# A change to a kernel

A Trainium2 kernel in raw Bass. Each change is traced through the code before it is run; then its result is given, and at the end why.

## The inputs

From the reference program:

~~~python
D_MODEL = 2048
BATCH = 1
SEQ = 256
DEPTH = 1
DN_HEADS = 16
DN_DK = 128
DN_DV = 128
DN_CONV = 4
DN_CHUNK = 64
DN_QK = DN_HEADS * DN_DK
DN_V = DN_HEADS * DN_DV
DA_HEADS = 16
DA_HEAD_DIM = 64
DA_V_DIM = 2 * DA_HEAD_DIM
DA_QK = DA_HEADS * 2 * DA_HEAD_DIM
DA_V = DA_HEADS * DA_V_DIM
Q_BLOCK = 128
D_FF = -(-8 * D_MODEL // (3 * 256)) * 256
DEEPNORM_ALPHA = (2 * DEPTH) ** 0.25
DEEPNORM_BETA = (8 * DEPTH) ** -0.25
LN_EPS = 1e-5
RMS_EPS = 1e-6
IN_SIZES = (DN_QK, DN_QK, DN_V, DN_V, DN_HEADS, DN_HEADS, DA_QK, DA_QK, DA_V, D_MODEL, D_MODEL)
D_IN = sum(IN_SIZES)
kernel_name = 'hybrid_gdn_diffattn_alibi_deepnorm'
_drawn_inputs = setup_inputs
def setup_inputs(seed: int = 0) -> dict:
    key = jax.random.key(seed)
    ks = jax.random.split(key, 16)
    f32 = jnp.float32
    bounds = _partition_bounds()
    def dense(k, shape, fan_in, gain=1.0):
        return jax.random.normal(k, shape, f32) * (gain * fan_in ** -0.5)
    col_scale = np.ones((D_IN,), np.float32)
    col_scale[bounds[2]:bounds[3]] = DEEPNORM_BETA
    col_scale[bounds[8]:bounds[9]] = DEEPNORM_BETA
    x = jax.random.normal(ks[0], (BATCH, SEQ, D_MODEL), f32)
    w_in = dense(ks[1], (DEPTH, D_MODEL, D_IN), D_MODEL) * jnp.asarray(col_scale)
    conv_w = dense(ks[2], (DEPTH, DN_CONV, 2 * DN_QK + DN_V), DN_CONV)
    a_log = jnp.log(jax.random.uniform(ks[3], (DEPTH, DN_HEADS), f32, 1.0, 16.0))
    dt = jnp.exp(jax.random.uniform(ks[4], (DEPTH, DN_HEADS), f32, math.log(1e-3), math.log(1e-1)))
    dt_bias = dt + jnp.log(-jnp.expm1(-dt))
    dn_norm_w = 1.0 + 0.02 * jax.random.normal(ks[5], (DEPTH, DN_DV), f32)
    da_lambda = 0.1 * jax.random.normal(ks[6], (DEPTH, 4, DA_HEAD_DIM), f32)
    da_norm_w = 1.0 + 0.02 * jax.random.normal(ks[7], (DEPTH, DA_V_DIM), f32)
    w_branch_a = dense(ks[8], (DEPTH, DN_V, D_MODEL), DN_V, DEEPNORM_BETA)
    w_branch_b = dense(ks[9], (DEPTH, DA_V, D_MODEL), DA_V, DEEPNORM_BETA)
    w_out = dense(ks[10], (DEPTH, D_MODEL, D_MODEL), D_MODEL, DEEPNORM_BETA)
    ln_g = 1.0 + 0.02 * jax.random.normal(ks[11], (DEPTH, 2, D_MODEL), f32)
    ln_b = 0.02 * jax.random.normal(ks[12], (DEPTH, 2, D_MODEL), f32)
    w_gate = dense(ks[13], (DEPTH, D_MODEL, D_FF), D_MODEL, DEEPNORM_BETA)
    w_up = dense(ks[14], (DEPTH, D_MODEL, D_FF), D_MODEL, DEEPNORM_BETA)
    w_down = dense(ks[15], (DEPTH, D_FF, D_MODEL), D_FF, DEEPNORM_BETA)
    return {'x': x, 'w_in': w_in, 'conv_w': conv_w, 'a_log': a_log, 'dt_bias': dt_bias,
            'dn_norm_w': dn_norm_w, 'da_lambda': da_lambda, 'da_norm_w': da_norm_w,
            'w_branch_a': w_branch_a, 'w_branch_b': w_branch_b, 'w_out': w_out,
            'ln_g': ln_g, 'ln_b': ln_b, 'w_gate': w_gate, 'w_up': w_up, 'w_down': w_down}
def setup_inputs(seed=0):
    import zlib
    import numpy as np
    out = dict(_drawn_inputs(seed))
    spreads = {}
    factors = {'a_log': 3.048, 'dn_norm_w': 8.0, 'da_lambda': 3.354, 'da_norm_w': 8.0}
    for name, (base, spread) in spreads.items():
        noise = np.random.default_rng([zlib.crc32(name.encode()), seed]).standard_normal(out[name].shape)
        drawn = base * np.exp(spread * noise) if base else spread * noise
        out[name] = __import__('jax').numpy.asarray(drawn.astype(out[name].dtype))
    for name, factor in factors.items():
        out[name] = (out[name] * factor).astype(out[name].dtype)
    return out
~~~

## The kernel

This version passes the check below. Parts that the changes do not touch are left out, as marked.

~~~python
import math
from contextlib import ExitStack
import numpy as np
import concourse.bass as bass
from concourse import mybir
F32 = mybir.dt.float32
I32 = mybir.dt.int32
F32R = mybir.dt.float32r
ALU = mybir.AluOpType
ACT = mybir.ActivationFunctionType
X = mybir.AxisListType.X
P = 128
D = 2048
SEQ = 256
TOK = SEQ // P
KC = D // P
HEADS = 16
HB = 4
NB = HEADS // HB
CH = 64
CONV = 4
D_FF = -(-8 * D // (3 * 256)) * 256
NG = 512
TK = 2
# ... lines 25 to 34 left out
TPG = KC // TK
RING = 4
AHEAD = 3
ALPHA = 2.0 ** 0.25
LAMBDA_INIT = 0.8 - 0.6 * math.exp(0.0)
LN_EPS = 1e-5
RMS_EPS = 1e-6
FG = D_FF // NG
PIECES = [(0, 4), (4, 8), (8, FG)]
BODY = 4 * TPG
N_DN, N_DA = 0, NB * BODY
N_GB = N_DA + NB * BODY
N_BR = N_GB + BODY
N_OUT = N_BR + 2 * BODY
N_FFN = N_OUT + BODY
# ... lines 50 to 64 left out
SC = {"beta": (0, 8), "g": (8, 16), "eg": (16, 24), "tail": (24, 32)}
# ... lines 66 to 68 left out
def build(nc, xT, xrow, weights, w_ab, consts, early, params, lam_in, ln_in, out):
    ctx = ExitStack()
    def sb(name, shape, dt=F32):
        return ctx.enter_context(nc.sbuf_tensor(name, shape, dt))
    def sem(name):
        return ctx.enter_context(nc.semaphore(name))
    with ctx:
        act_x = sb("act_x", [P, 2, KC, SEQ], F32R)
        act_a = sb("act_a", [P, 2, KC, SEQ], F32R)
        dn = ExitStack()
        def tmp(name, shape):
            return dn.enter_context(nc.sbuf_tensor(name, shape, F32))
# ... lines 81 to 95 left out
        act_b = sb("act_b", [P, 2, KC, SEQ], F32R)
        gates = sb("gates", [P, 2, TOK, D])
        y = gates[:, 0]
        lnp = gates[:, 1]
        raw = sb("raw", [P, RING, TK, NG])
        whi = sb("whi", [P, RING, TK, NG], F32R)
        wlo = sb("wlo", [P, RING, TK, NG], F32R)
# ... lines 103 to 107 left out
        sm = sb("sm", [P, 72])
# ... lines 109 to 113 left out
        lnst = sb("lnst", [P, TOK, 4, 6])
        lnmv = sb("lnmv", [P, TOK, 2])
# ... lines 116 to 122 left out
        pg = [[ctx.enter_context(nc.psum_tensor(f"pg{a}{t}", [P, NG], F32)) for t in range(TOK)] for a in range(2)]
        B = [ctx.enter_context(nc.psum_tensor(f"B{i}", [P, NG], F32)) for i in range(4)]
# ... lines 125 to 130 left out
        ident = c("ident")
        B4 = [b[:, :].rearrange("p (h d) -> p h d", h=HB) for b in B]
# ... lines 133 to 140 left out
        def flat(ap):
            return ap.rearrange("p a b -> p (a b)")
        def units(buf):
            return buf[:, :, :, :].rearrange("p t h d -> p (t h) d")
        xt4 = [cT[:, 0], cT[:, 1], cT[:, 2], flat(units(vn)).rearrange("p (h s) -> p h s", h=HB)]
        xres = [b[:, :, :].rearrange("p h s -> p (h s)").rearrange("p (t n) -> p t n", t=TOK) for b in (qT, kT)]
        w_first = flat(AT[:, :, :])[:, 0:NG].rearrange("p (k c) -> p k c", c=2 * HEADS)
        w_ab2 = act_a[:, 0, 0:4, :].rearrange("p a b -> p (a b)").rearrange("p (k c) -> p k c", c=4 * HEADS)
        warm = flat(TTf[:, :, :])
        def xt(a, b):
# ... lines 151 to 156 stand in the diff
        tile_used = sem("tile_used")
        evac = [sem("evac_even"), sem("evac_odd")]
        xt_full = [sem(f"xt_full{i}") for i in range(len(XP))]
        half_full = [sem(f"half_full{i}") for i in range(HALVED)]
        ab_full = sem("ab_full")
        first_hi = sem("first_hi")
        first_lo = sem("first_lo")
        zeros = sem("zeros")
        const_full = sem("const_full")
        ln_full = sem("ln_full")
        xres_full = [sem("xres_full0"), sem("xres_full1")]
        xres_used = sem("xres_used")
        out_full = sem("out_full")
# ... lines 170 to 176 stand in the diff
            pe_z dve_vn pe_so act_s act_o0 pe_ks dve_r pe_o1 dve_o1 pe_qtok act_osq act_sqq
            dve_oh pe_oT act_oT dve_oT
            pe_qkT act_qkT pe_s dve_s1 dve_mx act_exp dve_pd pe_pT act_pT pe_pv act_oss dve_oh2 pe_oT2
            act_oT2 dve_oT2 dve_m pe_mT act_mT dve_mT dve_qs pool_rs dve_ss pool_rinv pool_chain conv_chain build_chain scan_chain da_chain""".split()
        N = {n: sem(n) for n in once + counted}
        class Chain:
            def __init__(self, eng, sm_, base=0):
                self.eng, self.sem, self.base, self.n = eng, sm_, base, 0
            def __call__(self, ins):
                self.n += 1
                ins.then_inc(self.sem, 1)
                self.eng.wait_ge(self.sem, self.base + self.n)
        def hi(buf, k, n, t0=0, t1=SEQ):
            return buf[:, 0, bass.ds(k, n), t0:t1]
        def lo(buf, k, n, t0=0, t1=SEQ):
# ... lines 192 to 214 left out
        def _(sp):
# ... lines 216 to 218 left out
            def w_in(i):
                if i < HALVED:
                    sp.dma_start(raw[:, i, 0], weights[i][:, 0:NG]).then_inc(half_full[i], 16)
                    sp.dma_start(raw[:, i, 1], weights[i][:, NG:2 * NG]).then_inc(raw_full[i], 16)
                else:
                    sp.dma_start(raw[:, i].rearrange("p k n -> p (k n)"), weights[i]).then_inc(raw_full[i], 16)
# ... lines 225 to 235 left out
            def later(m):
                for r in range(RING):
                    sp.wait_ge(hi_done, RING * m + r - RING + 1)
                    sp.wait_ge(lo_done, RING * m + r - RING + 1)
                    sp.dma_start(raw[:, r].rearrange("p k n -> p (k n)"),
                                 weights[bass.ds(RING * m + r, 1)].rearrange("o p n -> (o p) n")
                                 ).then_inc(raw_full[r], 16)
# ... lines 243 to 246 left out
            for g in range(2):
                sp.dma_start(xres[g], xrow[g]).then_inc(xres_full[g], 16)
            for i in range(6):
# ... lines 250 to 252 left out
                if 1 <= i < 5:
                    a = slice((i - 1) * NG, i * NG)
                    sp.dma_start(lnp[:, :, a], ln_in[0, :, :, a]).then_inc(ln_full, 16)
                if i in (3, 5):
                    g = (i + 1) // 2
                    sp.wait_ge(xres_used, g - 1)
                    sp.dma_start(xres[g % 2], xrow[g]).then_inc(xres_full[g % 2], 16)
            at = out_m + 6
            with sp.Fori(at, total // RING) as m:
                later(m)
# ... lines 263 to 269 stand in the diff
            sp.wait_ge(out_full, 16 * 8)
        @block.tensor
        def _(pe):
            def mm(o, l, r, start=True, stop=True):
                return nc.tensor.matmul(o, l, r, start=start, stop=stop)
            def gemm_tile(n, q, a, k0, pair, last):
                r = q % RING
                if isinstance(n, int) and n < HALVED:
                    pe.wait_ge(first_hi, n + 1)
                    pe.wait_ge(first_lo, n + 1)
                else:
                    pe.wait_ge(hi_done, n + 1)
                    pe.wait_ge(lo_done, n + 1)
                for k in range(TK):
                    if isinstance(n, int) and n < HALVED and k == 1:
                        pe.wait_ge(hi_done, n + 1)
                        pe.wait_ge(lo_done, n + 1)
                    for t in range(TOK):
                        xh = a[:, 0, k0 + k, t * P:(t + 1) * P]
                        xl = a[:, 1, k0 + k, t * P:(t + 1) * P]
                        first = k0 + k == 0
                        mm(pg[pair][t][:, :], xh, whi[:, r, k, :], first, False)
# ... lines 292 to 297 stand in the diff
                        pe.wait_ge(N["act_ab2"], 1)
                        pe.wait_ge(N["dve_ab2"], 1)
                    for k in range(8 * (s - 2), 8 * (s - 1)):
                        if k in (8, 12):
                            pe.wait_ge(x_hi, k // 4 + 2)
                            pe.wait_ge(x_lo, k // 4 + 2)
                        for f in range(2):
                            last = mm(B[0][0:4 * HEADS, 0:SEQ], w_ab2[:, k, :], act_x[:, f, k, :],
# ... lines 306 to 315 left out
                if s == 8:
                    pe.wait_ge(N["dve_pro"], 1)
                    mm(B[2][:, 0:32], c("same"), g_all[:, :])
                    mm(B[2][:, 32:64], c("after"), g_all[:, :]).then_inc(N["pe_sc0"], 1)
# ... lines 320 to 326 left out
            def turn_conv(j, kind, half):
                pe.wait_ge(evac[[0, 1, 0][kind]], 2 * j + [1, 1, 2][kind])
# ... lines 329 to 474 left out
            def da_turn(j, which, half, e, first):
# ... lines 476 to 478 left out
                pe.wait_ge(N["dve_oT2"], 1 + HB * j - (1 if which == 0 and not first else 0))
# ... lines 480 to 519 left out
            def turn_rows(cnt):
                pe.wait_ge(N["dve_m"], 1 + cnt + 1)
                pe.wait_ge(N["dve_mT"], 1 + cnt)
                for t in range(TOK):
                    for i in range(4):
                        last = nc.tensor.transpose(B4[t][:, i, :], hraw[:, t, i * P:(i + 1) * P], ident)
                last.then_inc(N["pe_mT"], 1)
            def body(n, g, a, mixes=(), before=None):
                for i in range(4):
                    pair = i % 2
                    pe.wait_ge(evac[pair], g + i // 2)
                    for q in range(TPG):
                        s = i * TPG + q
                        if before:
                            before(s)
                        gemm_tile(n + s, s, a, TK * q, pair, q == TPG - 1)
                        for mix in mixes:
                            mix(s)
# ... lines 538 to 544 left out
            def da_turns(j, s, first):
                for which, slots in enumerate(DA_TURN_FIRST if first else DA_TURN):
                    if s in slots:
                        g = which if first else which + 1
                        da_turn(j, which, slots.index(s), (g % 2, 2 * NB + 2 * j + g // 2 + 1), first)
            body(N_DA, 2 * NB, act_x, [lambda s: dn_scan(NB - 1, s, True), lambda s: da_turns(0, s, True)])
            with pe.Fori(1, NB) as j:
# ... lines 552 to 568 stand in the diff
            pe.wait_ge(N["dve_oT2"], 1 + HEADS)
            g0 = 4 * NB + 2
            pair_of_groups(N_BR, g0, (act_a, act_b), None)
            with pe.Fori(1, NB) as j:
                pair_of_groups(N_BR + 2 * TPG * j, g0 + j, (act_a, act_b), lambda: turn_rows(j - 1))
# ... lines 574 to 590 stand in the diff
            def down(piece, n, g, tiles, buf, cnt, place):
# ... lines 592 to 597 stand in the diff
                        gemm_tile(n + tiles * i + q, tiles * i + q, buf, TK * q, i % 2, q == tiles - 1)
                        if i == 0 and q == 1:
                            turn_rows(cnt - 1)
            ffn_walk(pe, up, down)
        @block.scalar
        def _(act):
            def copy(o, i, scale=1.0):
                return nc.scalar.activation(o, i, ACT.Copy, scale=scale)
            def split(n, s):
                if isinstance(n, int) and n + s + AHEAD >= N_TILES:
                    return
                rounds, r = divmod(s + AHEAD, RING)
# ... lines 610 to 615 stand in the diff
                copy(act_x[:, 0, a:b, :], xt(a, b)).then_inc(x_hi, 1)
            def w_in(i):
                if i < HALVED:
                    act.wait_ge(half_full[i], 16)
                    copy(whi[:, i, 0], raw[:, i, 0]).then_inc(first_hi, 1)
                    act.wait_ge(raw_full[i], 16)
                    copy(whi[:, i, 1], raw[:, i, 1]).then_inc(hi_done, 1)
                else:
                    act.wait_ge(raw_full[i], 16)
                    copy(whi[:, i], raw[:, i]).then_inc(hi_done, 1)
# ... lines 626 to 631 left out
            copy(w_ab2[:, :, 0:2 * HEADS], w_first).then_inc(N["act_ab2"], 1)
# ... lines 633 to 660 left out
            def rows_out(pair, dst, func=ACT.Copy):
                for t in range(TOK):
                    last = nc.scalar.activation(dst(t), pg[pair][t][:, :], func)
                last.then_inc(evac[pair], 1)
            def dn_evac(n, i, j):
                act.wait_ge(tile_used, n)
# ... lines 667 to 672 left out
            def dn_conv(j, s):
                for kind, slots in enumerate(CONV_SLOTS):
                    if s in slots:
# ... lines 676 to 680 left out
                        for i in range(2):
                            h = 2 * half + i
                            last = nc.scalar.activation(cT[:, kind, h, :], B[0][:, i * SEQ:(i + 1) * SEQ], ACT.Copy,
                                                        scale=cw[:, kind, h, CONV - 1:CONV])
# ... lines 685 to 724 left out
            def body(n, evac_fn, mixes=()):
                for s in range(BODY):
                    split(n, s)
                    for mix in mixes:
                        mix(s)
                    if s % TPG == TPG - 1:
                        evac_fn(n + s + 1, s // TPG)
# ... lines 732 to 760 left out
            def da_mix(j, s):
                for h, s0 in enumerate(HEAD_SLOTS):
                    if s == s0 + 1:
                        act.wait_ge(N["dve_mx"], 1 + HB * j + h + 1)
                        for r, (a, b) in enumerate([(0, P), (P, 3 * P)]):
                            for m in range(2):
                                i = 2 * r + m
                                last = nc.scalar.activation(pr[:, m, a:b], pr[:, m, a:b], ACT.Exp,
                                                            bias=sm[:, 28 + i:29 + i], accum_out=sm[:, 32 + i:33 + i])
                        last.then_inc(N["act_exp"], 1)
                for h, s0 in enumerate(HEAD_SLOTS):
                    if s == s0 + 4:
                        act.wait_ge(N["pe_pT"], 1 + HB * j + h + 1)
                        act.wait_ge(N["pe_pv"], 1 + HB * j + h)
                        copy(pT[:, :], B[3][:, 0:3 * P]).then_inc(N["act_pT"], 1)
# ... lines 776 to 781 left out
                    if s == s0 + 7:
                        act.wait_ge(N["pe_oT2"], 1 + HB * j + h + 1)
                        copy(hi(act_b, HB * j + h, 1), B[0][:, 0:SEQ].unsqueeze(1)).then_inc(N["act_oT2"], 1)
# ... lines 785 to 789 left out
            def gb_evac(n, i):
                act.wait_ge(tile_used, n)
                rows_out(i % 2, lambda t: gates[:, 1, t, NG * i:NG * i + NG], ACT.Copy if i < 2 else ACT.Sigmoid)
            def gates_late(s):
                if 24 <= s < 30:
                    a, i = divmod(s - 24, 4)
                    if s == 24:
                        act.wait_ge(evac[0], 4 * NB + 2)
                        act.wait_ge(evac[1], 4 * NB + 1)
                    g = gates[:, a, :, NG * i:NG * i + NG]
                    nc.scalar.activation(g, g, ACT.Sigmoid).then_inc(N["act_sig"], 1)
            body(N_GB, gb_evac, [lambda s: da_mix(NB - 1, s), gates_late])
            def turn_rows(cnt, place):
                buf, k = place
                act.wait_ge(N["pe_mT"], 1 + cnt + 1)
                for t in range(TOK):
                    copy(hi(buf, k, 4, t * P, (t + 1) * P), B4[t]).then_inc(N["act_mT"], 1)
            def pair_of_groups(n, after):
                for s in range(2 * TPG):
                    split(n, s)
                    if s == 1 and after:
                        after()
# ... lines 812 to 844 stand in the diff
                        act.wait_ge(tile_used, n + TPG)
                        act.wait_ge(N["dve_m"], 1 + cnt)
                        for t in range(TOK):
                            last = nc.scalar.activation(vda[:, t, :], pg[0][t][:, :], ACT.Silu)
# ... lines 849 to 860 stand in the diff
            ch = Chain(pool, N["pool_chain"], 1)
            def root(o, x):
                a = half[:, 0:x.shape[1]]
                for i in range(3):
                    ch(G.tensor_tensor(a, o, o, ALU.mult))
                    ch(G.tensor_tensor(a, a, x, ALU.mult))
                    ch(G.tensor_scalar(a, a, -0.5, 1.5, ALU.mult, ALU.add))
# ... lines 868 to 880 left out
        def _(dve):
            V = nc.vector
            def tt(o, a, b, op):
                return V.tensor_tensor(o, a, b, op)
            def ts(o, a, s1, op0, s2=None, op1=None):
                if op1 is None:
                    return V.tensor_scalar(o, a, s1, None, op0)
                return V.tensor_scalar(o, a, s1, s2, op0, op1)
            def stt(o, a, s, b, op0, op1):
                return V.scalar_tensor_tensor(out=o, in0=a, scalar=s, in1=b, op0=op0, op1=op1)
            def seed(o, x):
                return ts(o.bitcast(I32), x.bitcast(I32), -0.5, ALU.mult, float(0x5F3759DF), ALU.add)
            def rsqrt(ch, o, x):
                a = sm[:, 64:64 + x.shape[1]]
                ch(seed(o, x))
                for _ in range(3):
                    ch(stt(a, o, -0.5, o, ALU.mult, ALU.mult))
                    ch(tt(a, a, x, ALU.mult))
                    ch(stt(o, a, 1.5, o, ALU.add, ALU.mult))
            def split(n, s):
                if isinstance(n, int) and n + s + AHEAD >= N_TILES:
                    return
                r = (s + AHEAD) % RING
# ... lines 904 to 909 stand in the diff
                a, b = XP[i]
                dve.wait_ge(x_hi, i + 1)
                tt(act_x[:, 1, a:b, :], xt(a, b), act_x[:, 0, a:b, :], ALU.subtract).then_inc(x_lo, 1)
            def w_in(i):
                if i < HALVED:
                    dve.wait_ge(first_hi, i + 1)
                    tt(wlo[:, i, 0], raw[:, i, 0], whi[:, i, 0], ALU.subtract).then_inc(first_lo, 1)
                    dve.wait_ge(hi_done, i + 1)
                    tt(wlo[:, i, 1], raw[:, i, 1], whi[:, i, 1], ALU.subtract).then_inc(lo_done, 1)
                else:
                    dve.wait_ge(hi_done, i + 1)
                    tt(wlo[:, i], raw[:, i], whi[:, i], ALU.subtract).then_inc(lo_done, 1)
# ... lines 922 to 929 left out
            def prologue(s):
                if s == 4:
                    dve.wait_ge(const_full, 48)
                    tt(pz[0:4 * HEADS, 3, :], ident[0:4 * HEADS, 0:2 * HEADS], ident[0:4 * HEADS, 2 * HEADS:4 * HEADS],
                       ALU.add).then_inc(N["dve_two"], 1)
# ... lines 935 to 942 left out
                if s == 5:
# ... lines 944 to 947 left out
                    stt(pz[:, 1, :], pz[:, 0, :], -1.0, pz[:, 0, :], ALU.mult, ALU.max).then_inc(N["dve_sc0"], 1)
                if s == 6:
# ... lines 950 to 961 left out
                    for t in range(TOK):
                        a = slice(t * HEADS, (t + 1) * HEADS)
                        pro(stt(g_all[:, a], e[:, a], -1.0, pz[:, 3, 0:HEADS], ALU.mult, ALU.mult))
                        g0 = SC["g"][0] + 4 * t
                        pro(V.tensor_copy(scal[:, :, g0:g0 + 4], g_all[:, a].rearrange("p (j h) -> p j h", h=HB)))
                    dve.wait_ge(N["act_lam"], 3)
                    ts(lam[:, 0:1], lam[:, 0:1], lam[:, 1:2], ALU.subtract, LAMBDA_INIT, ALU.add).then_inc(N["dve_pro"], 1)
                if s == 9:
                    dve.wait_ge(N["act_tot"], 1)
            def dn_conv(j, s):
# ... lines 972 to 977 left out
                for kind, slots in enumerate(CONV_SLOTS):
# ... lines 979 to 983 left out
                    for back in range(1, CONV):
                        for i in range(2):
# ... lines 986 to 988 left out
                            ins = stt(dst, B[0][:, i * SEQ:(i + 1) * SEQ - back], w, dst, ALU.mult, ALU.add)
# ... lines 990 to 1090 left out
            def body(n, mixes=()):
                for s in range(BODY):
                    split(n, s)
                    for mix in mixes:
                        mix(s)
# ... lines 1096 to 1107 left out
            def da_mix(j, s, ch):
# ... lines 1109 to 1112 left out
                for h, s0 in enumerate(HEAD_SLOTS):
                    if s == s0:
                        dve.wait_ge(N["pe_s"], 1 + HB * j + h + 1)
                        dve.wait_ge(N["act_oss"], 1 + HB * j + h)
                        for m in range(2):
                            ins = stt(pr[:, m, :], c("negdist"), sm[:, 44 + h:45 + h], B[1 + m][:, 0:3 * P],
                                      ALU.mult, ALU.add)
                        ins.then_inc(N["dve_s1"], 1)
# ... lines 1121 to 1123 left out
                        ts(sm[:, 28:32], sm[:, 24:28], -1.0, ALU.mult).then_inc(N["dve_mx"], 1)
                    if s == s0 + 2:
# ... lines 1126 to 1128 left out
                        for r, (a, b) in enumerate([(0, P), (P, 3 * P)]):
                            ins = ts(pr[:, 1, a:b], pr[:, 1, a:b], sm[:, 37 + 2 * r:38 + 2 * r], ALU.mult)
                        ch(ins)
                        for r, (a, b) in enumerate([(0, P), (P, 3 * P)]):
                            ins = stt(pr[:, 0, a:b], pr[:, 0, a:b], sm[:, 36 + 2 * r:37 + 2 * r], pr[:, 1, a:b],
                                      ALU.mult, ALU.subtract)
                        ins.then_inc(N["dve_pd"], 1)
# ... lines 1136 to 1153 left out
            def turn_rows(cnt, place):
                buf, k = place
                for t in range(TOK):
                    dve.wait_ge(N["act_mT"], 1 + 2 * cnt + t + 1)
                    ins = tt(lo(buf, k, 4, t * P, (t + 1) * P), B4[t], hi(buf, k, 4, t * P, (t + 1) * P), ALU.subtract)
                ins.then_inc(N["dve_mT"], 1)
            def branch(n, j, turned):
                for s in range(2 * TPG):
# ... lines 1162 to 1164 left out
                    if s == TPG - 1:
                        dve.wait_ge(tile_used, n + s + 1)
                        dve.wait_ge(N["pe_qkT"], 1 + 4 * NB)
                        dve.wait_ge(N["pe_mT"], 1 + j)
                        for t in range(TOK):
                            ins = tt(hraw[:, t, :], pg[0][t][:, :], gates[:, 0, t, bass.ds(NG * j, NG)], ALU.mult)
                        ins.then_inc(evac[0], 1)
                    if s == 2 * TPG - 1:
                        dve.wait_ge(tile_used, n + s + 1)
                        for t in range(TOK):
                            ins = tt(vda[:, t, :], pg[1][t][:, :], gates[:, 1, t, bass.ds(NG * j, NG)], ALU.mult)
                        ins.then_inc(evac[1], 1)
                        dve.wait_ge(evac[1], 4 * NB + 2 + j + 1)
                        tt(hraw[:, :, :], hraw[:, :, :], vda[:, :, :], ALU.add).then_inc(N["dve_m"], 1)
            dve.wait_ge(N["act_sig"], 6)
# ... lines 1180 to 1190 stand in the diff
                    ins = stt(y[:, t, g * NG:(g + 1) * NG], xres[g % 2][:, t, :], ALPHA, pg[g % 2][t][:, :],
                              ALU.mult, ALU.add)
                ins.then_inc(evac[g % 2], 1)
                dve.wait_ge(evac[g % 2], 4 * NB + 2 + NB + g // 2 + 1)
                for t in range(TOK):
# ... lines 1196 to 1233 stand in the diff
                dve.wait_ge(evac[0], g + 1)
                dve.wait_ge(N["pe_mT"], 1 + cnt)
                for t in range(TOK):
                    ins = tt(hraw[:, t, :], pg[1][t][:, :], vda[:, t, :], ALU.mult)
                ins.then_inc(N["dve_m"], 1)
                dve.wait_ge(N["dve_m"], 1 + cnt + 1)
                dve.sem_inc(evac[1], 1)
            def down_half(piece, n, g, i, tiles, cnt, place):
                for e in range(2):
                    for q in range(tiles):
                        split(n + 2 * tiles * i, e * tiles + q)
                        if i == e == 0 and q == 1:
                            turn_rows(cnt - 1, place)
                    dve.wait_ge(tile_used, n + 2 * tiles * i + (e + 1) * tiles)
                    for t in range(TOK):
# ... lines 1249 to 1267 stand in the diff
    cc = np.arange(CH)
    ic = i % CH
    out = np.zeros((P, NCONST), np.float32)
    def put(name, a):
        out[:, slice(*CONST[name])] = a
    put("ident", np.eye(P))
# ... lines 1274 to 1295 left out
def kernel(**inputs):
# ... lines 1297 to 1302 left out
    at = {"q": 0, "k": qkv, "v": 2 * qkv, "z": 3 * qkv}
# ... lines 1304 to 1354 left out
~~~

## The check

Each version is built for the chip and then run in the instruction-level simulator with its race detector on. The run must end, and the outputs must be finite and agree with the reference within bounds. A version can fail by a data race, a semaphore race, a deadlock, NaN or inf, wrong values, a read of memory that it has not written, or a refusal by the build. The simulator fills memory that was never written with NaN and refuses most reads of bytes that still belong to an earlier tile. The race detector takes semaphore waits and drains, with what follows from them, as order. Queue order serves between TensorE's matmuls and transposes, except in the row-tile case below; on another engine it does not order a compute instruction's write after an earlier compute instruction's read, whatever the distance. It also counts as data races, when nothing orders them, two engines on one PSUM bank and 32-partition quadrant, reads included; two matmuls from different row tiles of one tiling mode into one bank and quadrant; and two Pool instructions in which different Q7 cores both read or both write the same 16 partitions, the cores being counted from each operand's start partition. A wait on an engine's compute instruction covers its earlier compute instructions. Most reads of SBUF or PSUM bytes last written under another tensor's name are refused, padding included.

## Change 1, to the kernel above

~~~diff
--- before.py
+++ after.py
@@ -151,6 +151,17 @@
             return xt4[a // 4][:, a % 4:a % 4 + b - a, :]
         vr8, vn8, od8 = units(vr), units(vn), units(od)
         zs8 = zs[:, :, :].rearrange("p t n -> p (t n)").rearrange("p (i d) -> p i d", d=P)
+        def ring(r):
+            return whi[:, r], wlo[:, r]
+        def stay(i):
+            return [flat(act_b[:, f, 4 * i:4 * i + 4, :]).rearrange("p (k n) -> p k n", k=TK) for f in range(2)]
+        def out_at(q):
+            return stay(q) if q < RING else ring(q - RING)
+        def ffn_at(f):
+            return ring(f % RING) if f < RING or f >= TPG else stay(f - RING)
+        LAST = 2 * (FG - 8)
+        def end_at(s):
+            return stay(s - 3 * LAST) if 3 * LAST <= s < 3 * LAST + 2 else ring(s % RING)
         raw_full = [sem(f"raw_full{i}") for i in range(RING)]
         hi_done = sem("hi_done")
         lo_done = sem("lo_done")
@@ -170,7 +181,7 @@
         x_hi = sem("x_hi")
         x_lo = sem("x_lo")
         once = """pe_passed pe_ab pe_abT act_ab2 dve_ab2 act_abT dve_two pe_sc0 act_pro dve_pro dve_sc0 act_tot dve_lam act_lam
-            dve_x1 pe_x1T act_x1T dve_x1T act_var act_sig act_xn pro_chain ln_chain""".split()
+            dve_x1 pe_x1T act_x1T dve_x1T pe_y act_var act_sig act_xn pro_chain ln_chain""".split()
         counted = """pe_conv dve_conv act_silu dve_cw act_tap
             dve_rows pe_dt act_decay pe_ktok act_sqk dve_ktail pe_kk dve_at pe_a dve_t pe_p dve_p pe_t
             pe_p21 act_p21 pe_x21 act_x21 pe_v dve_v pe_kq dve_qk
@@ -263,7 +274,7 @@
             sp.wait_ge(N["dve_x1"], 8)
             sp.dma_start(lnp, ln_in[1]).then_inc(ln_full, 16)
             for i in range(8):
-                cq, t = divmod(i, TOK)
+                t, cq = divmod(i, 4)
                 sp.wait_ge(N["dve_x1"], 8 + i + 1)
                 sp.dma_start(out[0, t * P:(t + 1) * P, cq * NG:(cq + 1) * NG], y[:, t, cq * NG:(cq + 1) * NG]
                              ).then_inc(out_full, 16)
@@ -292,6 +303,16 @@
                         mm(pg[pair][t][:, :], xh, wlo[:, r, k, :], False, False)
                         end = mm(pg[pair][t][:, :], xl, whi[:, r, k, :], False, last and k == TK - 1)
                 end.then_inc(tile_used, 1)
+            def half_tile(m, at, x, k0, pair, t, first, last):
+                pe.wait_ge(hi_done, m + 1)
+                pe.wait_ge(lo_done, m + 1)
+                for k in range(TK):
+                    xh = x[:, 0, k0 + k, t * P:(t + 1) * P]
+                    xl = x[:, 1, k0 + k, t * P:(t + 1) * P]
+                    mm(pg[pair][t][:, :], xh, at[0][:, k, :], first and k == 0, False)
+                    mm(pg[pair][t][:, :], xh, at[1][:, k, :], False, False)
+                    end = mm(pg[pair][t][:, :], xl, at[0][:, k, :], False, last and k == TK - 1)
+                return end
             def prologue(s):
                 if s in (2, 3):
                     if s == 2:
@@ -552,17 +573,25 @@
                 body(N_DA + j * BODY, 2 * NB + 2 * j, act_x,
                      [lambda s: da_mix(j - 1, s, True), lambda s: da_turns(j, s, False)])
             body(N_GB, 4 * NB, act_x, [lambda s: da_mix(NB - 1, s, False)])
+            def first_up(n, g):
+                pe.wait_ge(evac[0], g)
+                for t in range(TOK):
+                    for f in range(TPG):
+                        if f % 2 == 0:
+                            pe.wait_ge(N["dve_x1T"], 4 * t + f // 2 + 1)
+                        end = half_tile(n + f, ffn_at(f), act_a, TK * f, 0, t, f == 0, f == TPG - 1)
+                        if t == 0 and f == 1:
+                            turn_x1(0, 3)
+                        if t == 0 and f >= 4:
+                            turn_x1(1, f - 4)
+                        if t == 1:
+                            end.then_inc(tile_used, 1)
             def pair_of_groups(n, g, regs, after, x1=False):
-                for i in range(2):
+                if x1:
+                    first_up(n, g)
+                for i in range(1 if x1 else 0, 2):
                     pe.wait_ge(evac[i], g)
                     for q in range(TPG):
-                        if x1 and i == 0:
-                            if q == 0:
-                                turn_x1(0)
-                            if q % 2 == 0:
-                                pe.wait_ge(N["dve_x1T"], q + 2)
-                            elif q < TPG - 1:
-                                turn_x1(q // 2 + 1)
                         gemm_tile(n + i * TPG + q, q, regs[i], TK * q, i, q == TPG - 1)
                         if i == 0 and q == 1 and after:
                             after()
@@ -574,17 +603,34 @@
             def merged_ready(s):
                 if s in (0, TPG - 2):
                     pe.wait_ge(N["dve_mT"], 1 + NB - (s == 0))
-            body(N_OUT, g0 + NB, act_x, [lambda s: turn_rows(NB - 1) if s == 1 else None], merged_ready)
-            def turn_x1(cq):
-                for t in range(TOK):
-                    i = TOK * cq + t
-                    pe.wait_ge(N["dve_x1"], i + 1)
-                    if i >= 4:
-                        pe.wait_ge(N["dve_x1T"], i - 3)
-                    for q in range(4):
-                        last = nc.tensor.transpose(B4[i % 4][:, q, :],
-                                                   y[:, t, (4 * cq + q) * P:(4 * cq + q + 1) * P], ident)
-                    last.then_inc(N["pe_x1T"], 1)
+            def turn_x1(t, cq):
+                i = 4 * t + cq
+                pe.wait_ge(N["dve_x1"], i + 1)
+                if i >= 4:
+                    pe.wait_ge(N["dve_x1T"], i - 3)
+                for q in range(4):
+                    last = nc.tensor.transpose(B4[i % 4][:, q, :],
+                                               y[:, t, (4 * cq + q) * P:(4 * cq + q + 1) * P], ident)
+                last.then_inc(N["pe_x1T"], 1)
+            for i in range(4):
+                pe.wait_ge(evac[i % 2], g0 + NB + i // 2)
+                if i < 3:
+                    for q in range(TPG):
+                        s = i * TPG + q
+                        merged_ready(s)
+                        gemm_tile(N_OUT + s, s, act_x, TK * q, i % 2, q == TPG - 1)
+                        if s == 1:
+                            turn_rows(NB - 1)
+                else:
+                    m = N_OUT + 3 * TPG
+                    for q in range(TPG):
+                        end = half_tile(m + q, out_at(q), act_x, TK * q, 1, 0, q == 0, q == TPG - 1)
+                    end.then_inc(N["pe_y"], 1)
+                    for o in range(TPG):
+                        q = (o + RING) % TPG
+                        half_tile(m + q, out_at(q), act_x, TK * q, 1, 1, o == 0, o == TPG - 1).then_inc(tile_used, 1)
+                        if o >= 5:
+                            turn_x1(0, o - 5)
             def up(n, g, cnt, place):
                 pair_of_groups(n, g, (act_a, act_a), (lambda: turn_rows(cnt - 1)) if place else None,
                                isinstance(n, int) and n == N_FFN)
@@ -592,6 +638,16 @@
                 pe.wait_ge(N["dve_mT"], 1 + cnt - 1)
                 for i in range(4):
                     pe.wait_ge(evac[i % 2], g + i // 2)
+                    if piece == 2 and i == 3:
+                        for t in range(TOK):
+                            for q in range(tiles):
+                                s = 3 * tiles + q
+                                end = half_tile(n + s, end_at(s), buf, TK * q, 1, t, q == 0, q == tiles - 1)
+                                if t == 1:
+                                    end.then_inc(tile_used, 1)
+                                elif q == tiles - 1:
+                                    end.then_inc(N["pe_y"], 1)
+                        continue
                     for q in range(tiles):
                         if piece == 2 and i == 0 and q == tiles - 2:
                             pe.wait_ge(N["dve_mT"], 1 + cnt)
@@ -610,6 +666,10 @@
                 act.wait_ge(raw_full[r], (16 // RING) * n + 16 * (rounds + 1))
                 act.wait_ge(tile_used, n + s)
                 copy(whi[:, r], raw[:, r]).then_inc(hi_done, 1)
+            def split_to(m, used, at):
+                act.wait_ge(raw_full[m % RING], 16 * (m // RING + 1))
+                act.wait_ge(tile_used, used)
+                copy(at[0], raw[:, m % RING]).then_inc(hi_done, 1)
             def x_in(i):
                 a, b = XP[i]
                 act.wait_ge(xt_full[i], 16)
@@ -812,33 +872,45 @@
             pair_of_groups(N_BR, None)
             with act.Fori(1, NB) as j:
                 pair_of_groups(N_BR + 2 * TPG * j, lambda: turn_rows(j - 1, (act_x, 4 * (j - 1))))
-            for s in range(BODY):
+            def normalize(i, t, cq):
+                act.wait_ge(N["act_var"], TOK * i + t + 1)
+                yv = y[:, t, cq * NG:(cq + 1) * NG]
+                nc.scalar.activation(yv, yv, ACT.Identity, bias=sm[:, 60 + t:61 + t], scale=sm[:, 58 + t:59 + t]
+                                     ).then_inc(N["act_xn"], 1)
+            def split_x1(t, cq):
+                i = 4 * t + cq
+                act.wait_ge(N["pe_x1T"], i + 1)
+                copy(act_a[:, 0, 4 * cq:4 * cq + 4, t * P:(t + 1) * P], B4[i % 4]).then_inc(N["act_x1T"], 1)
+            def split_ffn(f):
+                split_to(N_FFN + f, N_FFN + f - TPG + 1, ffn_at(f))
+            for s in range(2 * TPG + 5):
                 split(N_OUT, s)
                 if s == 1:
                     turn_rows(NB - 1, (act_x, 4 * (NB - 1)))
-            def normalize(i, cq):
-                for t in range(TOK):
-                    act.wait_ge(N["act_var"], i + 1)
-                    yv = y[:, t, cq * NG:(cq + 1) * NG]
-                    nc.scalar.activation(yv, yv, ACT.Identity, bias=sm[:, 60 + t:61 + t], scale=sm[:, 58 + t:59 + t]
-                                         ).then_inc(N["act_xn"], 1)
-            def split_x1(cq):
-                for t in range(TOK):
-                    i = TOK * cq + t
-                    act.wait_ge(N["pe_x1T"], i + 1)
-                    copy(act_a[:, 0, 4 * cq:4 * cq + 4, t * P:(t + 1) * P], B4[i % 4]).then_inc(N["act_x1T"], 1)
+            for q in range(TPG):
+                split_to(N_OUT + 3 * TPG + q, N_OUT + min(2 * TPG + 5 + q, 3 * TPG), out_at(q))
+            split_ffn(0)
+            split_ffn(1)
+            for cq in range(4):
+                normalize(0, 0, cq)
+            for f in range(2, 6):
+                split_ffn(f)
+                split_x1(0, f - 2)
+            normalize(0, 1, 0)
+            split_ffn(6)
+            normalize(0, 1, 1)
+            normalize(0, 1, 2)
+            split_ffn(7)
+            normalize(0, 1, 3)
+            for cq in range(4):
+                split_x1(1, cq)
+            for f in range(8, 12):
+                split_ffn(f)
             def up(n, g, cnt, place):
                 first = isinstance(n, int) and n == N_FFN
-                if first:
-                    normalize(0, 0)
-                    normalize(0, 1)
-                    split_x1(0)
-                for s in range(2 * TPG):
-                    split(n, s)
-                    if first and s in (0, 2, 4):
-                        if s < 4:
-                            normalize(0, s // 2 + 2)
-                        split_x1(s // 2 + 1)
+                for s in range(TPG - 1 if first else 0, 2 * TPG):
+                    if not first or s > TPG:
+                        split(n, s)
                     if s == 1 and place:
                         turn_rows(cnt - 1, place)
                     if s == TPG - 1:
@@ -849,12 +921,16 @@
                         last.then_inc(evac[0], 1)
             def down(piece, n, g, tiles, buf, cnt, place):
                 for s in range(4 * tiles):
-                    split(n, s)
+                    if piece < 2:
+                        split(n, s)
+                    elif s + AHEAD < 4 * tiles:
+                        split_to(n + s + AHEAD, n + min(s, 3 * tiles), end_at(s + AHEAD))
                     if s == 1:
                         turn_rows(cnt - 1, place)
             ffn_walk(act, up, down)
-            for cq in range(4):
-                normalize(1, cq)
+            for t in range(TOK):
+                for cq in range(4):
+                    normalize(1, t, cq)
         @block.gpsimd
         def _(pool):
             G = nc.gpsimd
@@ -904,6 +980,10 @@
                 dve.wait_ge(hi_done, n + s + AHEAD + 1)
                 dve.wait_ge(tile_used, n + s)
                 tt(wlo[:, r], raw[:, r], whi[:, r], ALU.subtract).then_inc(lo_done, 1)
+            def split_to(m, used, at):
+                dve.wait_ge(hi_done, m + 1)
+                dve.wait_ge(tile_used, used)
+                tt(at[1], raw[:, m % RING], at[0], ALU.subtract).then_inc(lo_done, 1)
             pro = Chain(dve, N["pro_chain"])
             V.memset(warm, 0.0).then_inc(zeros, 1)
             def x_in(i):
@@ -1180,11 +1260,18 @@
             branch(N_BR, 0, False)
             with dve.Fori(1, NB) as j:
                 branch(N_BR + 2 * TPG * j, j, True)
-            for g in range(4):
+            for g in range(3):
                 for q in range(TPG):
-                    split(N_OUT, g * TPG + q)
-                    if g == 0 and q == 1:
+                    s = g * TPG + q
+                    if s < 2 * TPG + 5:
+                        split(N_OUT, s)
+                    else:
+                        split_to(N_OUT + s + AHEAD, N_OUT + s, out_at(s - 2 * TPG - 5))
+                    if s == 1:
                         turn_rows(NB - 1, (act_x, 4 * (NB - 1)))
+                if g == 2:
+                    for q in range(AHEAD, TPG):
+                        split_to(N_OUT + 3 * TPG + q, N_OUT + 3 * TPG, out_at(q))
                 dve.wait_ge(tile_used, N_OUT + (g + 1) * TPG)
                 dve.wait_ge(xres_full[g % 2], 16 * (g // 2 + 1))
                 for t in range(TOK):
@@ -1196,38 +1283,69 @@
                     ins = V.bn_stats(lnst[:, t, g, :], y[:, t, g * NG:(g + 1) * NG])
                 ins.then_inc(xres_used, 1)
             lnc = Chain(dve, N["ln_chain"])
-            def moments():
-                for t in range(TOK):
-                    lnc(V.bn_aggr(lnmv[:, t, :], lnst[:, t, :, :].rearrange("p g s -> p (g s)")))
-                lnc(ts(sm[:, 56:58], lnmv[:, :, 1], LN_EPS, ALU.add))
-                rsqrt(lnc, sm[:, 58:60], sm[:, 56:58])
-                stt(sm[:, 60:62], lnmv[:, :, 0], -1.0, sm[:, 58:60], ALU.mult, ALU.mult).then_inc(N["act_var"], 1)
-            def gain(i, cq):
+            def moments(t):
+                lnc(V.bn_aggr(lnmv[:, t, :], lnst[:, t, :, :].rearrange("p g s -> p (g s)")))
+                lnc(ts(sm[:, 56 + t:57 + t], lnmv[:, t, 1:2], LN_EPS, ALU.add))
+                rsqrt(lnc, sm[:, 58 + t:59 + t], sm[:, 56 + t:57 + t])
+                stt(sm[:, 60 + t:61 + t], lnmv[:, t, 0:1], -1.0, sm[:, 58 + t:59 + t], ALU.mult, ALU.mult
+                    ).then_inc(N["act_var"], 1)
+            def gain(i, t, cq):
                 a = slice(cq * NG, (cq + 1) * NG)
-                for t in range(TOK):
-                    dve.wait_ge(N["act_xn"], 8 * i + TOK * cq + t + 1)
-                    lnc(tt(y[:, t, a], y[:, t, a], lnp[:, 0, a], ALU.mult))
-                    tt(y[:, t, a], y[:, t, a], lnp[:, 1, a], ALU.add).then_inc(N["dve_x1"], 1)
-            def split_x1(cq):
-                for t in range(TOK):
-                    i = TOK * cq + t
-                    dve.wait_ge(N["act_x1T"], i + 1)
-                    tt(act_a[:, 1, 4 * cq:4 * cq + 4, t * P:(t + 1) * P], B4[i % 4],
-                       act_a[:, 0, 4 * cq:4 * cq + 4, t * P:(t + 1) * P], ALU.subtract).then_inc(N["dve_x1T"], 1)
+                dve.wait_ge(N["act_xn"], 8 * i + 4 * t + cq + 1)
+                lnc(tt(y[:, t, a], y[:, t, a], lnp[:, 0, a], ALU.mult))
+                tt(y[:, t, a], y[:, t, a], lnp[:, 1, a], ALU.add).then_inc(N["dve_x1"], 1)
+            def split_x1(t, cq):
+                i = 4 * t + cq
+                dve.wait_ge(N["act_x1T"], i + 1)
+                tt(act_a[:, 1, 4 * cq:4 * cq + 4, t * P:(t + 1) * P], B4[i % 4],
+                   act_a[:, 0, 4 * cq:4 * cq + 4, t * P:(t + 1) * P], ALU.subtract).then_inc(N["dve_x1T"], 1)
+            def split_ffn(f):
+                split_to(N_FFN + f, N_FFN + f - TPG + 1, ffn_at(f))
+            def last_group(t):
+                yv = y[:, t, 3 * NG:4 * NG]
+                ins = stt(yv, xres[1][:, t, :], ALPHA, pg[1][t][:, :], ALU.mult, ALU.add)
+                if t == 1:
+                    ins.then_inc(evac[1], 1)
+                    dve.wait_ge(evac[1], 4 * NB + 2 + NB + 2)
+                else:
+                    lnc(ins)
+                lnc(V.bn_stats(lnst[:, t, 3, :], yv))
+                moments(t)
+            dve.wait_ge(N["pe_y"], 1)
+            dve.wait_ge(xres_full[1], 32)
+            last_group(0)
+            dve.wait_ge(ln_full, 64)
+            split_ffn(0)
+            split_ffn(1)
+            gain(0, 0, 0)
+            gain(0, 0, 1)
+            split_ffn(2)
+            split_x1(0, 0)
+            gain(0, 0, 2)
+            split_x1(0, 1)
+            split_ffn(3)
+            split_x1(0, 2)
+            gain(0, 0, 3)
+            split_ffn(4)
+            split_x1(0, 3)
+            split_ffn(5)
+            dve.wait_ge(tile_used, N_FFN)
+            last_group(1)
+            split_ffn(6)
+            gain(0, 1, 0)
+            gain(0, 1, 1)
+            split_ffn(7)
+            gain(0, 1, 2)
+            split_x1(1, 0)
+            gain(0, 1, 3)
+            for cq in range(1, 4):
+                split_x1(1, cq)
+            for f in range(8, 12):
+                split_ffn(f)
             def up(n, g, cnt, place):
                 first = isinstance(n, int) and n == N_FFN
-                if first:
-                    dve.wait_ge(xres_used, 4)
-                    moments()
-                    dve.wait_ge(ln_full, 64)
-                    gain(0, 0)
-                    split_x1(0)
-                for s in range(2 * TPG):
+                for s in range(TPG + 1 if first else 0, 2 * TPG):
                     split(n, s)
-                    if first and s in (0, 2, 4):
-                        gain(0, s // 2 + 1)
-                    if first and s in (1, 3, 5):
-                        split_x1((s + 1) // 2)
                     if s == 1 and place:
                         turn_rows(cnt - 1, place)
                 dve.wait_ge(tile_used, n + 2 * TPG)
@@ -1249,19 +1367,48 @@
                         yv = y[:, t, (2 * i + e) * NG:(2 * i + e + 1) * NG]
                         ins = stt(yv, yv, ALPHA if piece == 0 else 1.0, pg[e][t][:, :], ALU.mult, ALU.add)
                     ins.then_inc(evac[e], 1)
-                    if piece == 2:
-                        dve.wait_ge(evac[e], g + i + 1)
+            def down_last(n, g, tiles, cnt, place):
+                for i in range(4):
+                    for q in range(tiles):
+                        s = i * tiles + q
+                        if i < 3:
+                            split_to(n + s + AHEAD, n + s, end_at(s + AHEAD))
+                        if s == 1:
+                            turn_rows(cnt - 1, place)
+                    if i == 2:
+                        for s in range(3 * tiles, 4 * tiles - AHEAD):
+                            split_to(n + s + AHEAD, n + 3 * tiles, end_at(s + AHEAD))
+                    if i < 3:
+                        dve.wait_ge(tile_used, n + (i + 1) * tiles)
+                    for t in range(TOK):
+                        if i == 3 and t == 0:
+                            dve.wait_ge(N["pe_y"], 2)
+                        if i == 3 and t == 1:
+                            dve.wait_ge(tile_used, n + 4 * tiles)
+                        yv = y[:, t, i * NG:(i + 1) * NG]
+                        ins = stt(yv, yv, 1.0, pg[i % 2][t][:, :], ALU.mult, ALU.add)
+                        if i < 3 and t == 1:
+                            ins.then_inc(evac[i % 2], 1)
+                            dve.wait_ge(evac[i % 2], g + i // 2 + 1)
+                        else:
+                            lnc(ins)
+                        if i == 3:
+                            lnc(V.bn_stats(lnst[:, t, i, :], yv))
+                            moments(t)
+                            dve.wait_ge(ln_full, 80)
+                            for cq in range(4):
+                                gain(1, t, cq)
+                    if i < 3:
                         for t in range(TOK):
-                            ins = V.bn_stats(lnst[:, t, 2 * i + e, :], y[:, t, (2 * i + e) * NG:(2 * i + e + 1) * NG])
+                            ins = V.bn_stats(lnst[:, t, i, :], y[:, t, i * NG:(i + 1) * NG])
                         lnc(ins)
             def down(piece, n, g, tiles, buf, cnt, place):
-                for i in range(2):
-                    down_half(piece, n, g, i, tiles, cnt, place)
+                if piece == 2:
+                    down_last(n, g, tiles, cnt, place)
+                else:
+                    for i in range(2):
+                        down_half(piece, n, g, i, tiles, cnt, place)
             ffn_walk(dve, up, down)
-            moments()
-            dve.wait_ge(ln_full, 80)
-            for cq in range(4):
-                gain(1, cq)
 def _constants():
     i = np.arange(P)
     same = (i[:, None] // CH == i[None, :] // CH)
~~~

### Trace

1. The hunks, in order.
 - Helpers: `ring`, `stay` (views of `act_b`), `out_at`, `ffn_at`, `end_at`.
 - New semaphore `pe_y`.
 - SP stores outputs t-major.
 - PE: `half_tile`, `first_up`, new out-projection loop, `turn_x1(t, cq)`, and a split last group in piece 2.
 - ACT: `split_to`, per-t `normalize` and `split_x1`, hand-ordered splits, piece 2 through `end_at`.
 - DVE: `split_to`, out loop over three groups, per-t `moments`, `gain` and `split_x1`, `last_group`, `down_last`.

2. Constants: TPG=8, RING=4, AHEAD=3, D_FF=5632, FG=11, LAST=6. A `stay(i)` view holds 4*256 = 1024 elements, reshaped to [2, 512], the same as `whi[:, r]`. It is float32r, and i stays at most 3, so chunks 0..15 of `act_b`. Shapes and dtypes fit. No SBUF is added.

3. Out projection, weights. ACT `range(21)` splits tiles 3..23, then q=0..7 are tiles 24..31: q 0..3 to stay, q 4..7 to ring 0..3. Can q=0 overwrite `act_b` too early? It waits for `tile_used` N_OUT+21, and the branch matmuls that read `act_b` end at N_OUT. Ring 0 was last tile 20; q=4 waits for min(25,24)=24, so tiles 20..23 are finished. DVE takes s=21..23 as q 0..2, then q 3..7 at N_OUT+24. Each tile appears once on both engines, so `hi_done` and `lo_done` keep their numbering and SP's raw waits still match.

4. Could DVE block before it evacuates group 2? Its q 3..7 need `tile_used` N_OUT+24, raw loads and `hi_done`. PE reaches 24 with evac[0] from group 0. No cycle. Group 3 needs evac[1] from group 1, which is given earlier.

5. PE group 3: the t=0 pass increments `pe_y` to 1. The t=1 pass visits q=4,5,6,7,0,1,2,3 and increments `tile_used` each time, with `first` on o==0 and `last` on o==7. DVE `last_group(0)` reads pg[1][0] while PE writes pg[1][1]. These are separate [P, 512] fp32 tensors, a full bank each. The Trainium skill's PSUM page makes a collision a matter of the same bank and quadrant, so this pair is clean.

6. Weight reuse by FFN tiles: `split_ffn(f)` waits for N_FFN+f-7. With base N_FFN-8, f=0 waits for base+1, which is o=0, the last reader of ring 0. f=3 waits for o=3 (ring 3). f=4 waits for base+5, o=4, reader of stay(0); f=7 waits for o=7, stay(3). f=8 waits for N_FFN+1, the t=1 pass of ring(0) in `first_up`; f=11 waits for N_FFN+4. Next, `split` at s=9 makes tile 12 in ring 0 after N_FFN+9, past tile 8. ACT skips s=7,8 and DVE starts at 9, so the two agree.

7. Deadlock by hand.
 - PE after o=5 has `tile_used` N_FFN-2 and waits `dve_x1` 1. DVE needs `pe_y`, ln_full 64, ffn 0 (N_FFN-7) and ffn 1 (N_FFN-6): met. ACT has issued both splits, then four normalizes on act_var 1.
 - `dve_x1` reaches 2 and PE turns blocks 0 and 1. Block 2 needs `gain(0,0,2)`, after `split_x1(0,0)`, which needs ACT's ffn 2 (N_FFN-5) and pe_x1T 1: met.
 - ACT ffn 4 needs raw 4, so lo of ffn 0: done. DVE `split_x1(0,3)` needs `turn_x1(0,3)`, after `first_up` f=0,1, which need dve_x1T 1 and splits 0,1. Met.
 - Then DVE waits N_FFN (o=7 done) and runs `last_group(1)`; act_var 2 releases `normalize(0,1,0)`, then ACT ffn 6 needs lo 2. PE at f=4 waits dve_x1 5, supplied after DVE ffn 6. Turns (1,1), (1,2) and (1,3) need 6, 7, 8; gain(0,1,3) follows `split_x1(1,0)`, whose turn comes after f=4 and needs dve_x1T 1. PE f=7 needs DVE ffn 7, before that. No cycle.

8. Data of `first_up`: f=0,1 read chunks 0..3 of half t, covered by dve_x1T 4t+1; f=6 by 4t+4. The turns reuse banks `B4[i % 4]`: i=4 waits dve_x1T 1, and i=0 follows the dve_mT wait at s=6. Evacuation of the older contents is covered.

9. LayerNorm per t. `last_group` chains the stt before `bn_stats`, and the chain wait covers the earlier groups' statistics. Does dropping `xres_used` 4 lose an order? `lnc` on the last `bn_stats` replaces it. `rsqrt` scratch column 64 is shared by both t, but its last reader is chained before reuse. act_var reaches 1,2 then 3,4, matching TOK*i+t+1. act_xn values 8i+4t+cq+1 follow ACT's order in both norms. xres_full[1] 32 is the second load on that slot.

10. `lnp` is reloaded after dve_x1 8, the final gain of the first norm on either t, and 80 guards the second. Output i=4t+cq waits 9+i, the order of `gain(1, t, cq)`.

11. evac: group 3 gives one increment on evac[1] at t=1, with t=0 already chained; the wait value 4NB+2+NB+2 is the old one for g=3. `first_up` waits evac[0], given by group 2.

12. Piece 2: 24 tiles. 18,19 go to stay 0,1; 20..23 to ring 0..3. Tile 20 waits n+17 (tile 16 finished), 21 waits n+18 (tile 17); 22,23 replace 14,15. DVE writes 3..20 in its three groups, then 21..23 at n+18 before evacuating group 2, and PE's group 2 needs none of them. n is a multiple of 4, so `s % RING` agrees with `raw[:, m % RING]`. `pe_y` 2 guards pg[1][0]; n+24 guards pg[1][1]. Of PE's evac waits g, g, g+1, g+1, the increments for i=0 and i=1 meet the last two.

13. Does stay(0..1) clobber piece 2's operand? `ffn_walk`, which picks `buf`, is left out, as are the allocations that might overlay `act_b`. Piece 1's and older reads of `act_b` precede n+15. No printed line places piece 2's operand in `act_b`.

14. Stale readers of stay: ACT overwriting stay(0) hi for f=4 while DVE reads it for out q=0? PE waited `lo_done` for that tile before its increments, so `tile_used` carries the order. Later `turn_rows` writes into `act_b` wait for pe_mT, after `first_up`.

15. No fault is found. The riskiest access is the `act_b` reuse as weight storage, closed in the out and FFN phases by `tile_used` N_OUT+21 and N_FFN+f-7; the hidden buffer choice in piece 2 remains the residual doubt. The forecast is a pass.

Verdict before the run: it passes the check (chance of passing: 80 in 100).

### Result

The version passed the check. It also gave the right result on a Trainium2 chip.

## Why change 1 passed

A near version deadlocked:

~~~text
DeadlockException: Deadlock detected!
simulate(): machine quiescent with 8 timeline(s) still parked — deadlock:
  Core 0: DVE waits for ACT, ACT waits for PE, PE waits for DVE.
  The program has branches, so an instruction said to be still to come may never run.
  Core 0: DVE is stuck at I-13049 (EventSemaphore, just before kernel.py:964): hi_done (Sem104) is 392 and must be >= 393. ACT I-9752 (Activation, kernel.py:661) would add 1, but ACT is stuck at it; 207 more instructions would add to it.
[cut]
~~~

From that version to this one:

~~~diff
--- before.py
+++ after.py
@@ -900,15 +900,11 @@
             split_ffn(6)
             normalize(0, 1, 1)
-            split_x1(1, 0)
+            normalize(0, 1, 2)
             split_ffn(7)
-            normalize(0, 1, 2)
-            split_x1(1, 1)
-            split_ffn(8)
             normalize(0, 1, 3)
-            split_x1(1, 2)
-            split_ffn(9)
-            split_x1(1, 3)
-            split_ffn(10)
-            split_ffn(11)
+            for cq in range(4):
+                split_x1(1, cq)
+            for f in range(8, 12):
+                split_ffn(f)
             def up(n, g, cnt, place):
                 first = isinstance(n, int) and n == N_FFN
@@ -1338,16 +1334,13 @@
             split_ffn(6)
             gain(0, 1, 0)
+            gain(0, 1, 1)
             split_ffn(7)
+            gain(0, 1, 2)
             split_x1(1, 0)
-            gain(0, 1, 1)
-            split_x1(1, 1)
-            split_ffn(8)
-            gain(0, 1, 2)
-            split_x1(1, 2)
-            split_ffn(9)
             gain(0, 1, 3)
-            split_x1(1, 3)
-            split_ffn(10)
-            split_ffn(11)
+            for cq in range(1, 4):
+                split_x1(1, cq)
+            for f in range(8, 12):
+                split_ffn(f)
             def up(n, g, cnt, place):
                 first = isinstance(n, int) and n == N_FFN
~~~

The easiest place to break is the engine order around `split_ffn(8)`. With N_FFN = 384, `split_to` makes ACT wait there for `tile_used` 385. PE first gives that in `first_up` at t=1, f=0. Before it, at t=0, f=4..7, PE runs `turn_x1(1, f - 4)`, whose waits need `dve_x1` 5, 6, 7 and 8. So every `normalize(0, 1, cq)` and `gain(0, 1, cq)` must precede `split_ffn(8)`. Here ACT issues `normalize(0, 1, 3)` and DVE `gain(0, 1, 3)` before `for f in range(8, 12)`. This rule comes from the code's waits.

The near version put `split_ffn(8)` before `gain(0, 1, 2)` on DVE and before `normalize(0, 1, 3)` on ACT. Its message fits: DVE needs `hi_done` 393, which is tile 392 = N_FFN+8, and the value is 392. ACT is stuck at the copy that would add it, hence on `tile_used` 385. PE's wait is not printed; by the code it is likely `dve_x1` 7 in `turn_x1(1, 2)`, against the 6 that DVE had given. On ACT alone the old order would still close a cycle through `normalize(0, 1, 3)` and `dve_x1` 8 (not run).

The trace in hindsight. The forecast was right. Step 7 decided it: it walked the waits and placed `gain(0,1,3)` after `split_x1(1,0)`, whose turn was already possible. It stopped at ffn 7, though. Step 6 had "f=8 waits for N_FFN+1, the t=1 pass", but no step joined that to the four turns before t=1, the one ordering that the near version broke. Step 13 rested on the left-out `ffn_walk` and allocations; the pass settles that doubt for the simulator, and the right result on the chip supports it there. Step 8's bank order and step 12's counts hold as recounted.

To carry over. When weight splits are hand-ordered among other work on two engines, find for each split the PE increment that it waits for, list the waits PE meets before that increment, and check that both engines issue everything feeding those waits ahead of the split.
